# A change to a kernel

A Trainium2 kernel in raw Bass. Each change is traced through the code before it is run; then its result is given, and at the end why.

## The inputs

From the reference program:

~~~python
D_MODEL = 1024
BATCH = 1
SEQ = 256
DEPTH = 1
CHUNK = 64
EXPAND = 2
E_A = EXPAND * D_MODEL // 2
E_B = EXPAND * D_MODEL // 2
A_GROUPS = 8
A_BLOCK = 128
B_GROUPS = 8
CONV_WIDTH = 31
PLE_DIM = 256
NORM_EPS = 1e-6
LN_EPS = 1e-5
N_IN = 3 * E_A + 3 * E_B + 2 * D_MODEL
SPLIT_IDX = [E_A, 2 * E_A, 3 * E_A, 3 * E_A + E_B, 3 * E_A + 2 * E_B,
             3 * E_A + 3 * E_B, 3 * E_A + 3 * E_B + D_MODEL]
HEAD_DIM = 64
N_HEADS_A = 8
N_HEADS_B = 8
D_A = N_HEADS_A * HEAD_DIM
D_B = N_HEADS_B * HEAD_DIM
N_IDX_HEADS = 8
IDX_DIM = 64
D_RNN = 512
N_RNN_BLOCKS = 8
RNN_BLOCK = D_RNN // N_RNN_BLOCKS
CONV_WIDTH_2 = 4
LRU_C = 8.0
D_FF = 4 * D_MODEL
MOBA_BLOCK = 256
MOBA_TOPK = 3
DSA_MAX_TOPK = 256
Q_BLOCK = 128
N_BUCKETS = 32
MAX_DISTANCE = 128
N_BRANCHES = 3
N_ATTN_HEADS = N_HEADS_A + N_HEADS_B
EPS = 1e-6
NEG = -1e30
D_IN = sum(IN_SPLITS)
IN_OFFSETS = tuple(int(o) for o in np.cumsum(IN_SPLITS)[:-1])
_drawn_inputs = setup_inputs
def setup_inputs(seed=0):
    out = dict(first_inputs(seed))
    for name, value in second_inputs(seed + 1).items():
        if name != "x":
            out[name + "_2"] = value
    return out
def setup_inputs(seed=0):
    import zlib
    import numpy as np
    out = dict(_drawn_inputs(seed))
    spreads = {}
    factors = {'b_in': 3.315,
     'a_ln_g': 3.936,
     'a_ln_b': 6.404,
     'b_conv_b': 4.24,
     'b_gn_g': 3.392,
     'b_gn_b': 6.577,
     'ple_norm_g': 9.977,
     'b_r_2': 8.0,
     'b_i_2': 7.289,
     'a_bs': 2.895}
    for name, (base, spread) in spreads.items():
        noise = np.random.default_rng([zlib.crc32(name.encode()), seed]).standard_normal(out[name].shape)
        drawn = base * np.exp(spread * noise) if base else spread * noise
        out[name] = __import__('jax').numpy.asarray(drawn.astype(out[name].dtype))
    for name, factor in factors.items():
        out[name] = (out[name] * factor).astype(out[name].dtype)
    return out
~~~

## The kernel

This version passes the check below. Parts that the changes do not touch are left out, as marked.

~~~python
import numpy as np
import concourse.bass as bass
from concourse import mybir
from contextlib import ExitStack
F32 = mybir.dt.float32
F32R = mybir.dt.float32r
ALU = mybir.AluOpType
ACT = mybir.ActivationFunctionType
P = 128
S = 256
D = 1024
KD = D // P
NR = S // P
# ... lines 14 to 16 left out
DH = 64
HEADS = 8
# ... lines 19 to 28 left out
UW = 2048
SLOTS = 3
LRU_C = 8.0
C_BIN, C_NORM, C_CONVB, C_GNG, C_GNB, C_PLE, C_FIN, C_MIX = 0, 64, 72, 80, 88, 96, 104, 112
# ... lines 33 to 46 left out
FIRST = {}
for _c, (_kind, _j) in enumerate(UNITS):
    if _j == 0:
        FIRST[_kind] = _c
# ... lines 51 to 55 left out
POOL_WORDS = 1024
# ... lines 57 to 78 left out
def block_program(nc, I, onehot, causal, scratch, out):
    ctx = ExitStack()
    with ctx:
# ... lines 82 to 90 left out
        b_hi, b_lo = sb("b_hi", [P, KD, S], F32R), sb("b_lo", [P, KD, S], F32R)
        c_hi, c_lo = sb("c_hi", [P, NT, S], F32R), sb("c_lo", [P, NT, S], F32R)
        xT = sb("xT", [P, KD, S])
        abc = sb("abc", [P, 3 * UW])
        x_rows = abc[:, 0:UW].rearrange("p (r n) -> p r n", r=NR)
        v_rows = x_rows
        mix = abc[:, 0:UW].rearrange("p (t s) -> p t s", t=KD)
        gate_a = mix
        xn = abc[:, UW:2 * UW].rearrange("p (t s) -> p t s", t=KD)
        u_act = abc[:, UW:2 * UW].rearrange("p (t s) -> p t s", t=KD)
        gate_b = u_act
        conv = abc[:, 2 * UW:3 * UW].rearrange("p (t s) -> p t s", t=KD)
        sq1 = conv
        gates2 = abc[:, :].rearrange("p (t s) -> p t s", t=3 * KD)
        xcc = abc[:, 0:1024].rearrange("p (t s) -> p t s", t=NT)
        lru_r = abc[:, 1024:2048].rearrange("p (t s) -> p t s", t=NT)
        lru_i = abc[:, 2048:3072].rearrange("p (t s) -> p t s", t=NT)
        lru_a = abc[:, 3072:4096].rearrange("p (t s) -> p t s", t=NT)
# ... lines 109 to 114 stand in the diff
        qi = reg_d[:, 0:1024].rearrange("p (t s) -> p t s", t=NT)
        ki = reg_d[:, 1024:1280]
        score = reg_d[:, 1280:1664]
        keep = reg_d[:, 1664:2048]
        z = [reg_d[:, 0:384], reg_d[:, 384:768]]
        reg_e = sb("reg_e", [P, UW])
# ... lines 121 to 126 left out
        heads_sb = reg_e[0:32, 1808:1808 + P]
        qa = reg_e[:, 0:1024].rearrange("p (t s) -> p t s", t=NT)
        ka = reg_e[:, 1024:2048].rearrange("p (t s) -> p t s", t=NT)
# ... lines 130 to 137 stand in the diff
        kb = reg_f[:, 1024:2048].rearrange("p (t s) -> p t s", t=NT)
        relu_t = [reg_f[:, 0:384], reg_f[:, 384:768]]
        reg_w = sb("reg_w", [P, UW])
# ... lines 141 to 145 left out
        fin_bc = reg_w[:, 0:1024]
# ... lines 147 to 157 left out
        ones_r = ones[:, :].bitcast(F32R)
# ... lines 159 to 170 left out
        r_col = sb("r_col", [P, NR])
        wi = sb("wi", [P, NR, HEADS])
        top8 = sb("top8", [P, NR, HEADS])
        ssq = sb("ssq", [P, NR])
        rinv = sb("rinv", [P, NR])
        rstd = sb("rstd", [P, NR])
        diag = tmp[:, 1, 0:S].rearrange("p (r n) -> p r n", r=NR)
        table_probe = sb("table_probe", [1, 1])
        bn = sb("bn", [P, NR, 4, 6])
        mv = sb("mv", [P, NR, 2])
# ... lines 181 to 186 stand in the diff
        rr = sb("rr", [P, 16, NR])
        sums = ctx.enter_context(nc.psum_tensor("sums", [P, 4, 512], F32))
        U = [sums[:, i, :] for i in range(SLOTS)]
        M = [ctx.enter_context(nc.psum_tensor(f"misc{i}", [P, 512], F32)) for i in range(4)] + [sums[:, 3, :]]
        names = """loaded0 loaded1 loaded2 wiT_ready wi_T wi_ready x_loaded0 x_loaded1 vec_loaded vec2_loaded early_loaded
            late_loaded consts hi_ready lo_ready multiplied act_drained dve_drained vchain achain
# ... lines 193 to 196 left out
            ya_lo yb_hi yb_lo mg_hi mg_lo x1_hi x1_lo sq_ready ms_ready r1_std gate_sig x2_ready
            b2_hi b2_lo sq12 ms2_ready s2_std s3_pre s3_std rb_ready rcol_T rcol_ready gfree dots
            relu_done sc_step bias_rows_T rv_ready heads_ready sq_summed y_mm pool_lo_ready scratch_stored
# ... lines 200 to 207 stand in the diff
        bias_reloaded = [sems["bias_reloaded0"], sems["bias_reloaded1"]]
        Sm = sems
        block = ctx.enter_context(nc.Block())
        def unit_words(c):
            kind = UNITS[c][0]
            return {"ple": 1024, "ple2": 1024}.get(kind, UW)
        def ring_view(ring, c):
            kind = UNITS[c][0]
            if kind == "ki":
                return ring[:, c % SLOTS, :].rearrange("p (k n) -> p k n", k=KD)[:, :, 0:DH + HEADS]
            return ring[:, c % SLOTS, 0:unit_words(c)]
        off1 = {"u": 0, "v": 1024, "za": 2048, "ab": 3072, "ag": 4096, "zb": 5120, "ga": 6144, "gb": 7168}
        off2 = {"qa": 0, "ka": 512, "va": 1024, "qb": 1536, "kb": 2048, "vb": 2560, "qi": 3072, "ki": 3584,
                "wi": 3648, "xc": 3656, "yc": 4168, "g2": 4680}
# ... lines 222 to 266 left out
        def _(sy):
# ... lines 268 to 270 left out
            def load(c):
                if c >= SLOTS:
                    sy.wait_ge(Sm["lo_ready"], lo_count(c - SLOTS))
                    if shared(c - SLOTS):
                        sy.wait_ge(Sm["pool_lo_ready"], pool_count(c - SLOTS))
# ... lines 276 to 283 left out
                sy.dma_start(dst, unit_source(c)).then_inc(loaded[c % SLOTS], 16)
            for c in range(LOOP0):
# ... lines 286 to 290 left out
                if c == 1:
                    sy.dma_start(ws_rows, I["a_ws"][0].rearrange("g i j -> i g j")).then_inc(Sm["early_loaded"], 16)
                    sy.dma_start(bs_bc, I["a_bs"][0].partition_broadcast(P)).then_inc(Sm["early_loaded"], 16)
                    sy.dma_start(bias_v, I["b_in"][:, 1024:2048]).then_inc(Sm["early_loaded"], 16)
                    sy.dma_start(p_rows, I["p"][0, 0].rearrange("(r p) k -> p r k", p=P)
                                 ).then_inc(Sm["early_loaded"], 16)
                if c == FIRST["pb"] + 1:
                    sy.wait_ge(Sm["yb_ready"], 4)
                    sy.dma_start(causal_sb, causal).then_inc(Sm["late_loaded"], 16)
                    sy.dma_start(onehot_sb, onehot).then_inc(Sm["late_loaded"], 16)
                    sy.dma_start(relb_sb, I["rel_bias_2"]).then_inc(Sm["late_loaded"], 16)
                    sy.wait_ge(Sm["gfree"], 1)
# ... lines 303 to 307 left out
                if c == FIRST["wo"]:
                    sy.wait_ge(Sm["pv_mm"], 2 * HEADS)
                    sy.dma_start(fin_bc, I["final_norm_g_2"].partition_broadcast(P)).then_inc(Sm["late_loaded"], 16)
                if c == FIRST["gate"]:
                    sy.wait_ge(Sm["rv_ready"], 2)
                    sy.dma_start(scratch, rv_sb.rearrange("p (a u) -> p a u", a=1).to_broadcast([P, P // COPIES, BW])
                                 ).then_inc(Sm["scratch_stored"], 16)
                    sy.wait_ge(Sm["scratch_stored"], 16)
                if c == FIRST["gate"] + 1:
                    load_bias(sy, 0)
                    load_bias(sy, 1)
            with sy.Fori(0, LOOP_PAIRS // PAIRS_A_TURN) as i:
                for q in range(PAIRS_A_TURN):
                    for half in range(2):
                        c = LOOP0 + 2 * q + half
                        sy.wait_ge(Sm["lo_ready"], 6 * i + lo_count(c - SLOTS))
                        if half == 0:
# ... lines 325 to 329 left out
                        sy.dma_start(dst, src).then_inc(loaded[c % SLOTS], 16)
            c = LOOP0 + 2 * LOOP_PAIRS
            sy.wait_ge(Sm["lo_ready"], lo_count(c - SLOTS))
# ... lines 333 to 339 stand in the diff
        @block.gpsimd
        def _(gp):
            for t, val in ((ident, 0.0), (ones, 1.0), (o128, 1.0 / P), (o1024, 1.0 / D)):
                gp.memset(t[:, :], val).then_inc(Sm["consts"], 1)
            gp.memset(sel_var[:, :, :], 0.0).then_inc(Sm["consts"], 1)
            gp.memset(sel_bc[:, :, :], 0.0).then_inc(Sm["consts"], 1)
            gp.wait_ge(Sm["consts"], 6)
            gp.affine_select(out=ident[:, :], in_=ident[:, :], compare_op=ALU.not_equal, fill=1.0, base=0,
                             pattern=[[-1, P]], channel_multiplier=1).then_inc(Sm["consts"], 1)
            gp.affine_select(out=sel_var[:, :, :], in_=sel_var[:, :, :], compare_op=ALU.not_equal, fill=1.0 / P,
                             base=0, pattern=[[1, NT], [-1, NT]], channel_multiplier=0).then_inc(Sm["consts"], 1)
# ... lines 351 to 356 stand in the diff
                    gp.memset(w_gates, 0.0).then_inc(Sm["gfree"], 1)
                if shared(c):
                    gp.wait_ge(Sm["hi_ready"], c + 1)
                    for w0 in (0, POOL_WORDS) if pool_alone(c) else (POOL_WORDS,):
                        cols = slice(w0, w0 + POOL_WORDS)
                        gp.tensor_tensor(wlo[:, c % SLOTS, cols], raw[:, c % SLOTS, cols],
                                         whi[:, c % SLOTS, cols].bitcast(F32), ALU.subtract
                                         ).then_inc(Sm["pool_lo_ready"], 1)
                if FIRST["out"] + 2 < c <= FIRST["out"] + 5:
                    n = c - FIRST["out"] - 2
                    gp.wait_ge(Sm["sq_ready"], n + 1)
                    if n > 1:
                        gp.wait_ge(Sm["sq_summed"], n - 1)
                    gp.tensor_tensor(sq1[:, 0:2, :], sq1[:, 0:2, :], sq1[:, 2 * n:2 * n + 2, :], ALU.add
# ... lines 371 to 374 left out
                if kind == "ag":
                    gp.wait_ge(Sm["act_drained"], c - 1)
# ... lines 377 to 381 left out
                elif kind == "za":
                    gp.wait_ge(Sm["act_drained"], c - 1)
                    gp.tensor_tensor(u_act[:, 2 * j:2 * j + 2, :], u_act[:, 2 * j:2 * j + 2, :],
                                     tmp[:, (8 + j) % 3, :].rearrange("p (t s) -> p t s", t=2), ALU.mult
                                     ).then_inc(Sm["u_gated"], 1)
            for n in range(1, 4):
                gp.wait_ge(Sm["sq1_done"], n + 1)
                if n > 1:
                    gp.wait_ge(Sm["sq1_summed"], n - 1)
                gp.tensor_tensor(sq1[:, 0:2, :], sq1[:, 0:2, :], sq1[:, 2 * n:2 * n + 2, :], ALU.add
                                 ).then_inc(Sm["sq1_summed"], 1)
                gp.wait_ge(Sm["sq2_done"], n + 1)
                if n > 1:
                    gp.wait_ge(Sm["sq2_summed"], n - 1)
                gp.tensor_tensor(sq2[:, 0:2, :], sq2[:, 0:2, :], sq2[:, 2 * n:2 * n + 2, :], ALU.add
                                 ).then_inc(Sm["sq2_summed"], 1)
            gp.wait_ge(Sm["km_ready"], 2)
            for h in range(HEADS):
                wait_bias(gp, h // 2)
                if h >= 2:
                    gp.wait_ge(Sm["z_ready"], h - 1)
                bt = bias_t[:, (h // 2) % 2, h % 2, :]
                gp.tensor_tensor(bkm[h % 2][:, 0:S], bt, keep[:, 0:S], ALU.add).then_inc(Sm["bkm_ready"], 1)
                gp.tensor_tensor(bkm[h % 2][:, S:S + P], bt[:, P:S], keep[:, S:S + P], ALU.add
                                 ).then_inc(Sm["bkm_ready"], 1)
                if h % 2:
                    pair = h // 2 + 2
                    gp.wait_ge(Sm["bkm_ready"], 2 * (h + 1))
                    load_bias(gp, pair)
            for pair in range(6, 8):
                gp.wait_ge(Sm["z_ready"], 2 * (pair - 1))
                load_bias(gp, pair)
        @block.scalar
        def _(act):
            chain = [0]
            def link(ins):
                chain[0] += 1
                ins.then_inc(Sm["achain"], 1)
                act.wait_ge(Sm["achain"], chain[0])
# ... lines 421 to 427 left out
            for r in range(NR):
                act.wait_ge(Sm[f"x_loaded{r}"], 16)
                act.activation(abc[:, 2 * UW + D * r:2 * UW + D * (r + 1)], x_rows[:, r, :], ACT.Square,
                               accum_out=ssq[:, r:r + 1]).then_inc(Sm["ssq_ready"], 1)
            act.wait_ge(Sm["rinv_ready"], 1)
            act.activation(rstd[:, :], rinv[:, :], ACT.Sqrt).then_inc(Sm["rstd_ready"], 1)
            hi(0)
            for k in range(KD):
                act.wait_ge(Sm["xn_ready"], k + 1)
                act.activation(a_hi[:, k, :], xn[:, k, :], ACT.Copy).then_inc(Sm["in_hi"], 1)
            hi(1)
            def drain_tiles(c, dst, func, col):
                act.wait_ge(Sm["multiplied"], c + 1)
                for n in range(2):
                    ins = act.activation(dst(n), U[c % SLOTS][:, S * n:S * n + S], func,
                                         bias=vec[:, col + n:col + n + 1])
# ... lines 444 to 447 left out
            def take_tmp():
# ... lines 449 to 452 left out
                elif n >= 11:
                    act.wait_ge(Sm["u_gated"], n - 10)
                return n % 3
            def gn_square(b):
                act.wait_ge(Sm["d_ready"], 2 * (b + 1))
                act.activation(gn_sq, conv[:, 4 * b:4 * b + 4, :], ACT.Square).then_inc(Sm["gsq_ready"], 1)
            def gn_std(b):
                act.wait_ge(Sm["gvar_ready"], b + 1)
                act.activation(gs, M[2][0:NT, 0:S], ACT.Sqrt, bias=LN_EPS).then_inc(Sm["gstd_ready"], 1)
            def gn_silu(b):
                act.wait_ge(Sm["hn_ready"], 2 * (b + 1))
                for t in range(4 * b, 4 * b + 4):
                    act.activation(conv[:, t, :], conv[:, t, :], ACT.Silu, bias=vec[:, C_GNB + t:C_GNB + t + 1],
                                   scale=vec[:, C_GNG + t:C_GNG + t + 1]).then_inc(Sm["silu_ready"], 1)
            for c in range(1, FIRST["pa"] + 1):
# ... lines 468 to 497 left out
                if c == 2:
                    act.wait_ge(Sm["pT_ready"], 1)
                    act.activation(c_hi[:, 0:2, :], M[4][:, :].rearrange("p (k s) -> p k s", k=2), ACT.Copy
# ... lines 501 to 506 stand in the diff
                        act.wait_ge(Sm["wsT_ready"], h + 1)
                        ins = act.activation(wsT[:, 4 * h:4 * h + 4, :],
                                             M[h][:, :].rearrange("p (g i) -> p g i", g=4), ACT.Copy)
                        ins.then_inc(Sm["wsT_sb"], 1)
                if c == FIRST["u"] + 1:
                    act.wait_ge(Sm["vvar_ready"], 1)
                    act.activation(rstd[:, :], rinv[:, :], ACT.Sqrt).then_inc(Sm["vstd_ready"], 1)
                if kind == "zb":
                    act.wait_ge(Sm["y_a"], j + 1)
                    act.activation(b_hi[:, 2 * j:2 * j + 2, :], mix[:, 2 * j:2 * j + 2, :], ACT.Copy
# ... lines 517 to 536 left out
            for j in range(4):
                hi(FIRST["pb"] + 2 + j)
                act.wait_ge(Sm["mg_added"], j + 1)
# ... lines 540 to 542 left out
            act.wait_ge(Sm["lam_abs"], 1)
            act.activation(sp[:, 1, :], sp[:, 0, :], ACT.Exp, scale=-1.0).then_inc(Sm["lam_exp"], 1)
# ... lines 545 to 556 left out
            act.activation(r3_bc[:, :], M[4][:, 0:S], ACT.Sqrt, bias=EPS).then_inc(Sm["r1_std"], 1)
# ... lines 558 to 561 left out
            for j in range(4):
# ... lines 563 to 569 left out
                act.activation(sq1[:, 2 * j:2 * j + 2, :], xT[:, 2 * j:2 * j + 2, :], ACT.Square
                               ).then_inc(Sm["sq1_done"], 1)
                for k in (2 * j, 2 * j + 1):
                    ins = act.activation(sq2[:, k, :], xT[:, k, :], ACT.Square, scale=vec[:, C_FIN + k:C_FIN + k + 1])
                ins.then_inc(Sm["sq2_done"], 1)
# ... lines 575 to 583 left out
            def exps(h):
                act.wait_ge(Sm["z_ready"], h + 1)
                for r, cols in ((1, slice(0, S)), (0, slice(S, S + P))):
                    act.activation(z[h % 2][:, cols], z[h % 2][:, cols], ACT.Exp, bias=nmx[:, h, r:r + 1],
                                   accum_out=rs[:, h, r:r + 1]).then_inc(Sm["exp_done"], 1)
# ... lines 589 to 597 left out
            for c in range(FIRST["qi"] + 1, FIRST["pc2"] + 1):
# ... lines 599 to 607 left out
                if c == LRU_AT + 1:
                    for t in range(NT):
                        act.wait_ge(Sm["ri_ready"], t + 1)
                        act.activation(lru_r[:, t, :], M[t][:, 0:S], ACT.Sigmoid, bias=vec2[:, D_BR + t:D_BR + t + 1])
                        act.activation(lru_i[:, t, :], M[t][:, S:2 * S], ACT.Sigmoid,
                                       bias=vec2[:, D_BI + t:D_BI + t + 1]).then_inc(Sm["ri_act"], 1)
# ... lines 614 to 645 left out
            for j in range(6):
                if j < 4:
                    hi(FIRST["pc2"] + 3 + j)
                if j >= 4:
                    for half in range(2):
                        n = 2 * (j - 4) + half
                        act.wait_ge(Sm["mg_added"], 4 + n + 1)
                        act.activation(b_hi[:, 2 * n:2 * n + 2, :], merged[:, 2 * n:2 * n + 2, :], ACT.Copy,
                                       scale=0.5).then_inc(Sm["m2_hi"], 1)
# ... lines 655 to 677 left out
            def hi_at(slot, count_loaded, count_mult):
                act.wait_ge(loaded[slot], count_loaded)
                act.wait_ge(Sm["multiplied"], count_mult)
                act.activation(whi[:, slot, :], raw[:, slot, :], ACT.Copy).then_inc(Sm["hi_ready"], 1)
            def loop_body(i, last=False):
                for q in range(PAIRS_A_TURN):
                    for half in range(2):
                        c = LOOP0 + 2 * q + half
                        n = c + 2
                        if not (last and n > LOOP0 + 6):
                            hi_at(n % SLOTS, 32 * i + 16 * (n // SLOTS + 1), 6 * i + (n - SLOTS + 1))
                        if half == 1:
                            act.wait_ge(Sm["multiplied"], 6 * i + c)
                            act.wait_ge(Sm["h_lo"], 3 * i + q + 1)
                            act.activation(tmp[:, 0, :].rearrange("p (t s) -> p t s", t=2), sums[:, 2:4, S:2 * S],
                                           ACT.Copy).then_inc(Sm["act_drained"], 1)
                            act.wait_ge(Sm["sq_up"], 3 * i + q + 2)
                            b = 2 * ((q + 1) % 3)
                            act.activation(b_hi[:, b:b + 2, :], tmp[:, 1, :].rearrange("p (t s) -> p t s", t=2),
                                           ACT.Copy).then_inc(Sm["h_hi"], 1)
            with act.Fori(0, LOOP_PAIRS // PAIRS_A_TURN - 1) as i:
                loop_body(i)
# ... lines 700 to 710 stand in the diff
            def link(ins):
                chain[0] += 1
                ins.then_inc(Sm["vchain"], 1)
                ve.wait_ge(Sm["vchain"], chain[0])
            def col(t, n):
                return t[:, n:n + 1]
            def lo(c):
# ... lines 718 to 720 left out
                dst, src, part = ring_view(wlo, c), ring_view(raw, c), ring_view(whi, c)
                if shared(c):
                    dst, src, part = (ap[:, 0:UW - POOL_WORDS] for ap in (dst, src, part))
                ve.tensor_tensor(dst, src, part.bitcast(F32), ALU.subtract).then_inc(Sm["lo_ready"], 1)
            def split_lo(dst, src, part, done):
                ve.tensor_tensor(dst, src, part.bitcast(F32), ALU.subtract).then_inc(Sm[done], 1)
# ... lines 727 to 760 left out
            def conv_taps(n):
                for _ in range(n):
# ... lines 763 to 773 left out
                    if k == 0:
                        ve.wait_ge(Sm["h_ready"], pair + 2)
                        ve.tensor_scalar(dst, h_pad[:, t, 0:S], col(w_conv, t), col(vec, C_CONVB + t),
                                         ALU.mult, ALU.add).then_inc(Sm["tap"], 1)
                    else:
                        ve.scalar_tensor_tensor(dst, h_pad[:, t, k:k + S], col(w_conv, k * KD + t), acc,
                                                ALU.mult, ALU.add).then_inc(Sm["tap"], 1)
# ... lines 781 to 871 left out
                ve.tensor_tensor(dst, two(U[c % SLOTS][:, :]), by, ALU.mult).then_inc(Sm["dve_drained"], 1)
# ... lines 873 to 900 left out
                ve.tensor_tensor(tiles, tiles, two(tmp[:, j % 3, :]), ALU.add).then_inc(Sm["mg_added"], 1)
# ... lines 902 to 908 left out
            ve.scalar_tensor_tensor(sp[:, 0, :], lam, -1.0, lam, ALU.mult, ALU.max).then_inc(Sm["lam_abs"], 1)
# ... lines 910 to 925 left out
                ve.tensor_scalar(sp[:, 7, :], sp[:, 6, :], -LRU_C, None, ALU.mult).then_inc(Sm["lam_ready"], 1)
# ... lines 927 to 933 left out
                ve.tensor_tensor(tiles, tiles, two(U[c % SLOTS][:, :]), ALU.add).then_inc(Sm["dve_drained"], 1)
# ... lines 935 to 959 left out
            for j in range(4):
# ... lines 961 to 973 left out
                ve.tensor_tensor(tiles, tiles, two(tmp[:, j % 3, :]), ALU.add).then_inc(Sm["x2_ready"], 1)
# ... lines 975 to 978 left out
            ve.tensor_tensor(r8_bc[:, :], M[0][:, 0:S], r8_bc[:, :], ALU.add).then_inc(Sm["s3_pre"], 1)
# ... lines 980 to 985 left out
            def score_step(h):
                ve.wait_ge(Sm["relu_done"], h + 1)
                for r, cols in ((1, slice(0, S)), (0, slice(S, S + P))):
# ... lines 989 to 992 left out
                    else:
                        ve.wait_ge(Sm["sc_step"], 2 * h - (r == 1))
                        ve.scalar_tensor_tensor(score[:, cols], relu_t[h % 2][:, cols], wi[:, r, h:h + 1],
                                                score[:, cols], ALU.mult, ALU.add).then_inc(Sm["sc_step"], 1)
            topk = [0]
            def top_rounds(n):
                for _ in range(n):
# ... lines 1000 to 1002 left out
                    for r, v in views:
                        ve.wait_ge(Sm["km_step"], 4 * i - (r == 1)) if i else ve.wait_ge(Sm["sc_step"], 18)
                        ve.max(top8[:, r, :], v).then_inc(Sm["km_step"], 1)
                    for r, v in views:
                        ve.wait_ge(Sm["km_step"], 4 * i + 2 - (r == 1))
                        ve.match_replace(v, top8[:, r, :], v, TAKEN).then_inc(Sm["km_step"], 1)
            def logits(h):
# ... lines 1010 to 1020 left out
                for r, cols, b in ((1, slice(0, S), b1), (0, slice(S, S + P), b0)):
                    ve.tensor_tensor_reduce(out=z[h % 2][:, cols], in0=M[h % 2][:, cols], in1=b, scale=1.0,
                                            scalar=-3.4e38, op0=ALU.add, op1=ALU.max, accum_out=mx[:, h, r:r + 1]
                                            ).then_inc(Sm["mx_ready"], 1)
                ve.wait_ge(Sm["mx_ready"], 2 * (h + 1))
                ve.tensor_scalar(nmx[:, h, :], mx[:, h, :], -1.0, None, ALU.mult).then_inc(Sm["z_ready"], 1)
            def normalise(h):
                ve.wait_ge(Sm["exp_done"], 2 * (h + 1))
                link(ve.reciprocal(rr[:, h, :], rs[:, h, :]))
                for r, cols in ((1, slice(0, S)), (0, slice(S, S + P))):
                    ve.tensor_scalar(z[h % 2][:, cols], z[h % 2][:, cols], rr[:, h, r:r + 1], None, ALU.mult
# ... lines 1032 to 1035 left out
            for c in range(FIRST["qi"] + 1, FIRST["pc2"] + 1):
                kind, j = UNITS[c - 1]
                lo(c + 2)
                d = c - 1
# ... lines 1040 to 1056 stand in the diff
                                             None, ALU.mult).then_inc(Sm["wi_ready"], 1)
                    drain(d, xc[:, 2 * j:2 * j + 2, TAPS2 - 1:TAPS2 - 1 + S], bc)
                elif kind == "yc":
                    drain(d, two(tmp[:, j, :]), bc)
                elif kind in ("kb", "ka", "qb", "qa"):
                    dst = {"kb": kb, "ka": ka, "qb": qb, "qa": qa}[kind]
                    if kind == "qa" and j == 0:
# ... lines 1064 to 1066 left out
                elif kind in ("vb", "va"):
                    dst = vb if kind == "vb" else va
                    ve.wait_ge(Sm["multiplied"], d + 1)
                    for r in range(NR):
                        ins = ve.tensor_scalar(dst[:, r, S * j:S * j + S], U[d % SLOTS][:, S * r:S * r + S],
                                               r_col[:, r:r + 1], None, ALU.mult)
# ... lines 1073 to 1079 left out
                if kind == "qi" and j == 1:
                    ve.wait_ge(Sm["s2_std"], 1)
                    link(ve.reciprocal(r2_bc[:, :], r2_bc[:, :]))
                    for k in range(KD):
                        ve.scalar_tensor_tensor(xT[:, k, :], xT[:, k, :], col(vec, C_FIN + k), r2_bc[:, :],
                                                ALU.mult, ALU.mult).then_inc(Sm["x3_ready"], 1)
# ... lines 1086 to 1088 left out
                if c == IDX_AT + 4:
                    for r, cols in ((1, slice(0, S)), (0, slice(S, S + P))):
                        ve.wait_ge(Sm["sc_step"], 16)
                        ve.wait_ge(Sm["late_loaded"], 16 * 7)
                        ve.scalar_tensor_tensor(score[:, cols], score[:, cols], IDX_SCALE, causal_sb[:, cols],
                                                ALU.mult, ALU.add).then_inc(Sm["sc_step"], 1)
                if kind == "xc" and j == 1:
                    ve.wait_ge(Sm["xcc_ready"], 1)
                    ve.wait_ge(Sm["dve_drained"], drained_count(d))
                    for k in range(TAPS2):
                        for t in range(NT):
# ... lines 1100 to 1103 left out
                            else:
                                ve.wait_ge(Sm["xcc_ready"], NT * (k - 1) + t + 2)
                                ve.scalar_tensor_tensor(xcc[:, t, :], xc[:, t, k:k + S],
                                                        col(vec2, D_CW2 + NT * k + t), xcc[:, t, :], ALU.mult,
                                                        ALU.add).then_inc(Sm["xcc_ready"], 1)
                if TOP_AT <= c < TOP_AT + 4:
                    top_rounds(KEEP // 8 // 4)
                if c == TOP_AT + 4:
                    ve.wait_ge(Sm["km_step"], 4 * (KEEP // 8))
# ... lines 1113 to 1145 left out
            for n in range(6):
# ... lines 1147 to 1162 left out
                if kind != "pc2":
                    for half in range(2):
                        t = 4 * j + 2 * half
                        tiles = merged[:, t:t + 2, :]
                        if half == 0:
                            ve.wait_ge(Sm["vchain"], chain[0])
# ... lines 1169 to 1173 left out
                        else:
                            ins.then_inc(Sm["mg_added"], 1)
                    if kind == "pa2":
                        for half in range(2):
                            t = 4 * j + 2 * half
                            ve.wait_ge(Sm["m2_hi"], 2 * j + half + 1)
# ... lines 1180 to 1182 left out
                else:
                    ve.wait_ge(Sm["vchain"], chain[0])
                    ve.wait_ge(Sm["dve_drained"], drained_count(c))
                lo(c + 3)
            for j in range(4):
# ... lines 1188 to 1190 left out
                if j == 0:
                    ve.wait_ge(Sm["x3_ready"], KD)
                ve.tensor_tensor(tiles, tiles, two(U[c % SLOTS][:, :]), ALU.add).then_inc(Sm["dve_drained"], 1)
# ... lines 1194 to 1204 left out
            ve.reciprocal(rr[:, 0, :], rinv[:, :]).then_inc(Sm["r4_ready"], 1)
# ... lines 1206 to 1213 left out
            def relu_squares(drained, summed, count, slot):
                ve.wait_ge(Sm["act_drained"], drained)
                ve.tensor_tensor(two(tmp[:, 0, :]), sums[:, 2:4, 0:S], two(tmp[:, 0, :]), ALU.add
                                 ).then_inc(Sm["up_summed"], 1)
                ve.wait_ge(Sm["up_summed"], summed)
# ... lines 1219 to 1221 left out
            def loop_body(i, last=False):
                for q in range(PAIRS_A_TURN):
                    for half in range(2):
                        c = LOOP0 + 2 * q + half
                        if half == 1:
                            relu_squares(3 * i + (act0 + q + 1), 3 * i + (q + 1), 3 * i + (q + 2), (q + 1) % 3)
                        n = c + 2
                        if not (last and n > LOOP0 + 6):
# ... lines 1230 to 1232 left out
                                             ).then_inc(Sm["lo_ready"], 1)
            with ve.Fori(0, LOOP_PAIRS // PAIRS_A_TURN - 1) as i:
                loop_body(i)
# ... lines 1236 to 1261 stand in the diff
                return pe.transpose(dst, src[:, r, P * k:P * k + P], ident[:, :])
            def begin(c):
                pe.wait_ge(Sm["lo_ready"], lo_count(c))
# ... lines 1265 to 1295 left out
            def arriving(units, h, l, arrive, early=6, between=None):
                def tile_products(c, k):
                    hs, ls = slot3w(whi, c % SLOTS, KD), slot3w(wlo, c % SLOTS, KD)
                    for n in range(2):
                        dst, cols = U[c % SLOTS][:, S * n:S * n + S], slice(P * n, P * n + P)
# ... lines 1301 to 1319 left out
            def arrival(hi_done, lo_done, tiles_each=1, before=0):
                def arrive(k, part):
                    pe.wait_ge(Sm[lo_done if part else hi_done], before + k // tiles_each + 1)
                return arrive
            def rows_out(c, h, l, bias=None):
                begin(c)
# ... lines 1326 to 1333 stand in the diff
            def vectors_T(tile, n, at):
                pe.transpose(M[4][:, at:at + n], vec_rows[0:n, tile, :], ident[0:n, 0:n]).then_inc(Sm["vecs_T"], 1)
            for r in range(NR):
# ... lines 1337 to 1351 left out
            def conv_mean(b):
                pe.wait_ge(Sm["tap"], TAPS * NT * (b + 1))
                if b == 0:
                    pe.wait_ge(Sm["mix_ready"], KD)
# ... lines 1356 to 1375 left out
            for c in range(FIRST["pa"]):
                kind, j = UNITS[c]
                if kind == "v":
                    if j == 0:
                        pe.wait_ge(Sm["bv_lo"], 1)
# ... lines 1381 to 1498 left out
            def values(t):
                v, head = (vb, 2 * t) if t < PAIRS // 2 else (va, 2 * t - HEADS)
                cols = [slice(DH * (head + n), DH * (head + n) + DH) for n in range(2)]
# ... lines 1502 to 1507 left out
                for n, q in enumerate(halves):
                    pe.matmul(M[4][q, a + P:a + S], v[:, 1, cols[n]], pT[n][:, S:S + P], start=False, stop=True
# ... lines 1510 to 1519 left out
            for c in range(FIRST["ki"], FIRST["pc2"]):
                kind, j = UNITS[c]
                if kind in ("vb", "va"):
                    rows_out(c, b_hi, b_lo)
                elif kind == "ki":
                    begin(c)
                    product(U[c % SLOTS][0:DH + HEADS, 0:S], weights(c % SLOTS, KD, 0, DH + HEADS), tiles(b_hi, b_lo), KD
# ... lines 1527 to 1533 stand in the diff
                        ins = pe.matmul(M[3][:, r:r + 1], r_bc[0:1, P * r:P * r + P], ones[0:1, 0:1], start=True,
                                        stop=True)
# ... lines 1536 to 1542 stand in the diff
                    ins.then_inc(Sm["wi_T"], 1)
                if IDX_AT <= c < IDX_AT + 4:
                    if c == IDX_AT + 1:
                        pe.wait_ge(Sm["wi_ready"], NR)
                    if c == IDX_AT:
                        pe.wait_ge(Sm["dve_drained"], drained_count(FIRST["ki"]))
                    dots(c - IDX_AT)
                if c == LRU_AT:
                    pe.wait_ge(Sm["relu_done"], HEADS)
# ... lines 1552 to 1599 left out
            def down_block(slot, h0, first, last):
                wh = whi[:, slot, :].rearrange("p (k n) -> p k n", k=2)
                wl = wlo[:, slot, :].rearrange("p (k n) -> p k n", k=2)
                for r in range(NR):
                    rows = slice(P * r, P * r + P)
                    for half in range(2):
                        cols = slice(512 * half, 512 * half + 512)
                        dst = M[2 * r + half][:, :]
                        for k in range(2):
                            hh, hl = b_hi[:, h0 + k, rows], b_lo[:, h0 + k, rows]
                            pe.matmul(dst, hh, wh[:, k, cols], start=first and k == 0, stop=False,
                                      skip_group_check=True)
# ... lines 1612 to 1619 stand in the diff
            def pairs(i, first=False):
                for q in range(PAIRS_A_TURN):
                    c = LOOP0 + 2 * q
                    pe.wait_ge(Sm["lo_ready"], 6 * i + lo_count(c))
                    if not (first and q == 0):
                        pe.wait_ge(Sm["up_summed"], 3 * i + q)
# ... lines 1626 to 1667 left out
~~~

## The check

Each version is built for the chip and then run in the instruction-level simulator with its race detector on. The run must end, and the outputs must be finite and agree with the reference within bounds. A version can fail by a data race, a semaphore race, a deadlock, NaN or inf, wrong values, a read of memory that it has not written, or a refusal by the build. The simulator fills memory that was never written with NaN and refuses most reads of bytes that still belong to an earlier tile. The race detector takes semaphore waits and drains, with what follows from them, as order. Queue order serves between TensorE's matmuls and transposes, except in the row-tile case below; on another engine it does not order a compute instruction's write after an earlier compute instruction's read, whatever the distance. It also counts as data races, when nothing orders them, two engines on one PSUM bank and 32-partition quadrant, reads included; two matmuls from different row tiles of one tiling mode into one bank and quadrant; and two Pool instructions in which different Q7 cores both read or both write the same 16 partitions, the cores being counted from each operand's start partition. A wait on an engine's compute instruction covers its earlier compute instructions. Most reads of SBUF or PSUM bytes last written under another tensor's name are refused, padding included.

## Change 1, to the kernel above

~~~diff
--- before.py
+++ after.py
@@ -109,6 +109,7 @@
         lru_b = abc[:, 4096:5120].rearrange("p (t s) -> p t s", t=NT)
         y_rows = abc[:, 0:UW].rearrange("p (r n) -> p r n", r=NR)
         y_sq = abc[:, UW:UW + D]
+        y_g = abc[:, 2 * UW:2 * UW + D].rearrange("p (r n) -> p r n", r=NR)
         reg_d = sb("reg_d", [P, KD * (S + PAD)])
         h_pad = reg_d[:, :].rearrange("p (t s) -> p t s", t=KD)
         sq2 = reg_d[:, 0:UW].rearrange("p (t s) -> p t s", t=KD)
@@ -130,8 +131,8 @@
         x4_rows = reg_e[:, :].rearrange("p (r n) -> p r n", r=NR)
         reg_f = sb("reg_f", [P, UW])
         bias_v = reg_f[0:1, 0:1024]
-        bias_hi = b_hi[0:1, 0:4, :].rearrange("p t s -> p (t s)")
-        bias_lo = b_lo[0:1, 0:4, :].rearrange("p t s -> p (t s)")
+        bias_rows = b_hi[:, 0:4, :].rearrange("p t s -> p (t s)")
+        bias_hi, bias_lo = bias_rows[0:1, :], bias_rows[32:33, :]
         p_rows = reg_f[:, 1024:1536].rearrange("p (r k) -> p r k", r=NR)
         merged = reg_f[:, :].rearrange("p (t s) -> p t s", t=KD)
         qb = reg_f[:, 0:1024].rearrange("p (t s) -> p t s", t=NT)
@@ -181,6 +182,7 @@
         gs, gr = r2_bc[0:NT, :], r8_bc[0:NT, :]
         wiT = r3_bc[DH:DH + HEADS, :]
         sp = sb("sp", [P, 8, NT])
+        fin_sq = sp[:, 0, :]
         mx = sb("mx", [P, 16, NR])
         nmx = sb("nmx", [P, 16, NR])
         rs = sb("rs", [P, 16, NR])
@@ -200,8 +202,8 @@
             bias_loaded0 bias_loaded1 xcc_ready ri_ready ri_act lru_act lru_dve yc_act g_act
             km_ready bkm_ready s_mm z_ready exp_done p_ready t_mm pT_copied pv_mm o_hi o_lo yc_hi
             yc_lo m2_hi m2_lo x4_hi x4_lo x4T x4_copied r4_ssq r4_ready sq_up h_hi h_lo fin_y
-            fin_ssq fin_inv fin_std fin_out stored bias_reloaded0 bias_reloaded1 mg_added km_step
-            mx_ready up_summed x3_ready u_gated bv_hi bv_lo mix_ready sq1_done sq2_done sq1_summed sq2_summed s2_ready r2_done lam_abs lam_exp lam_ready""".split()
+            fin_ssq fin_inv fin_std fin_out fin_act fin_g stored bias_reloaded0 bias_reloaded1 mg_added km_step
+            mx_ready up_summed x3_ready u_gated bv_zero bv_hi bv_lo mix_ready sq1_done sq2_done sq1_summed sq2_summed s2_ready r2_done lam_abs lam_exp lam_ready""".split()
         sems = {n: sem(n) for n in names}
         loaded = [sems["loaded0"], sems["loaded1"], sems["loaded2"]]
         bias_loaded = [sems["bias_loaded0"], sems["bias_loaded1"]]
@@ -333,7 +335,7 @@
             sy.dma_start(slot3(raw, c % SLOTS, 2), w_down[:, FF // S - 1, :, :]).then_inc(loaded[c % SLOTS], 16)
             for n in range(2 * NR):
                 r, cols = n // 2, slice(512 * (n % 2), 512 * (n % 2) + 512)
-                sy.wait_ge(Sm["fin_out"], n + 1)
+                sy.wait_ge(Sm["fin_act" if n % 2 else "fin_out"], r + 1)
                 sy.dma_start(out[0].rearrange("(r p) d -> r p d", p=P)[r][:, cols], y_rows[:, r, cols]
                              ).then_inc(Sm["stored"], 16)
             sy.wait_ge(Sm["stored"], 16 * 2 * NR)
@@ -351,6 +353,7 @@
             gp.affine_select(out=sel_bc[:, :, :], in_=sel_bc[:, :, :], compare_op=ALU.not_equal, fill=1.0, base=0,
                              pattern=[[-1, NT], [0, P]], channel_multiplier=1).then_inc(Sm["consts"], 1)
             gp.memset(h_pad[:, :, 0:PAD], 0.0).then_inc(Sm["h_ready"], 1)
+            gp.memset(bias_rows.bitcast(F32), 0.0).then_inc(Sm["bv_zero"], 1)
             for c in range(FIRST["gate"] + 1):
                 if c == FIRST["pa"] + 4:
                     gp.wait_ge(Sm["yb_ready"], 4)
@@ -501,6 +504,7 @@
                                    ).then_inc(Sm["pT_hi"], 1)
                 if c == 4:
                     act.wait_ge(Sm["early_loaded"], 64)
+                    act.wait_ge(Sm["bv_zero"], 1)
                     act.activation(bias_hi, bias_v, ACT.Copy).then_inc(Sm["bv_hi"], 1)
                 if c == 7:
                     for h in range(2):
@@ -700,11 +704,17 @@
             loop_body(LOOP_PAIRS // PAIRS_A_TURN - 1, last=True)
             act.activation(table_probe[:, :], ones[0:1, 0:1], ACT.Sqrt)
             for r in range(NR):
-                act.wait_ge(Sm["fin_y"], r + 1)
-                act.activation(y_sq, y_rows[:, r, :], ACT.Square, accum_out=ssq[:, r:r + 1]
-                               ).then_inc(Sm["fin_ssq"], 1)
+                for half in range(2):
+                    n = 2 * r + half
+                    act.wait_ge(Sm["fin_y"], n + 1)
+                    act.activation(y_sq[:, 512 * half:512 * half + 512], y_rows[:, r, 512 * half:512 * half + 512],
+                                   ACT.Square, accum_out=fin_sq[:, n:n + 1]).then_inc(Sm["fin_ssq"], 1)
                 act.wait_ge(Sm["fin_inv"], r + 1)
                 act.activation(rstd[:, r:r + 1], rinv[:, r:r + 1], ACT.Sqrt).then_inc(Sm["fin_std"], 1)
+                act.wait_ge(Sm["fin_std"], r + 1)
+                act.wait_ge(Sm["fin_g"], r + 1)
+                act.activation(y_rows[:, r, 512:1024], y_g[:, r, :], ACT.Copy, scale=rstd[:, r:r + 1]
+                               ).then_inc(Sm["fin_act"], 1)
         @block.vector
         def _(ve):
             chain = [0]
@@ -1040,17 +1050,17 @@
                 if kind == "qi":
                     drain(d, qi[:, 2 * j:2 * j + 2, :], bc)
                 elif kind == "ki":
-                    ve.wait_ge(Sm["rcol_T"], 1)
-                    ve.tensor_copy(r_col[:, :], M[3][:, 0:NR]).then_inc(Sm["rcol_ready"], 1)
-                    ve.wait_ge(Sm["rcol_ready"], 1)
                     ve.wait_ge(Sm["multiplied"], d + 1)
                     for half in range(2):
                         ve.tensor_tensor(ki[DH * half:DH * half + DH, :], U[d % SLOTS][0:DH, 0:S], r_bc[0:DH, :],
-                                         ALU.mult).then_inc(Sm["rcol_ready"], 1)
+                                         ALU.mult)
                     ve.tensor_copy(wiT, U[d % SLOTS][DH:DH + HEADS, 0:S]).then_inc(Sm["dve_drained"], 1)
                 elif kind == "xc":
                     if j == 0:
                         ve.memset(xc[:, :, 0:TAPS2 - 1], 0.0).then_inc(Sm["xcc_ready"], 1)
+                        ve.wait_ge(Sm["rcol_T"], 1)
+                        ve.tensor_copy(r_col[:, :], M[3][:, 0:NR]).then_inc(Sm["rcol_ready"], 1)
+                        ve.wait_ge(Sm["rcol_ready"], 1)
                         ve.wait_ge(Sm["wi_T"], 1)
                         for r in range(NR):
                             ve.tensor_scalar(wi[:, r, :], M[3][:, HEADS * (r + 1):HEADS * (r + 2)], r_col[:, r:r + 1],
@@ -1236,26 +1246,24 @@
             loop_body(LOOP_PAIRS // PAIRS_A_TURN - 1, last=True)
             ve.wait_ge(Sm["r4_ready"], 1)
             ve.wait_ge(Sm["x4_copied"], 4)
-            for r in range(NR):
-                ve.wait_ge(Sm["y_mm"], r + 1)
-                for half in range(2):
-                    cols = slice(512 * half, 512 * half + 512)
-                    ins = ve.scalar_tensor_tensor(y_rows[:, r, cols], M[2 * r + half][:, :], rr[:, 0, r:r + 1],
-                                                  x4_rows[:, r, cols], ALU.mult, ALU.add)
-                    if half == 0:
-                        chain[0] += 1
-                        ins.then_inc(Sm["vchain"], 1)
-                ins.then_inc(Sm["fin_y"], 1)
             ve.wait_ge(Sm["late_loaded"], 16 * 8)
             for r in range(NR):
-                ve.wait_ge(Sm["fin_ssq"], r + 1)
+                for half in range(2):
+                    n, cols = 2 * r + half, slice(512 * half, 512 * half + 512)
+                    ve.wait_ge(Sm["y_mm"], n + 1)
+                    ve.scalar_tensor_tensor(y_rows[:, r, cols], M[n][:, :], rr[:, 0, r:r + 1],
+                                            x4_rows[:, r, cols], ALU.mult, ALU.add).then_inc(Sm["fin_y"], 1)
+                ve.wait_ge(Sm["fin_y"], 2 * r + 2)
+                ve.tensor_tensor(y_g[:, r, :], y_rows[:, r, 512:1024], fin_bc[:, 512:1024], ALU.mult
+                                 ).then_inc(Sm["fin_g"], 1)
+                ve.wait_ge(Sm["fin_ssq"], 2 * r + 2)
+                link(ve.tensor_tensor(ssq[:, r:r + 1], fin_sq[:, 2 * r:2 * r + 1], fin_sq[:, 2 * r + 1:2 * r + 2],
+                                      ALU.add))
                 link(ve.tensor_scalar(rinv[:, r:r + 1], ssq[:, r:r + 1], 1.0 / D, EPS, ALU.mult, ALU.add))
                 ve.reciprocal(rinv[:, r:r + 1], rinv[:, r:r + 1]).then_inc(Sm["fin_inv"], 1)
                 ve.wait_ge(Sm["fin_std"], r + 1)
-                for half in range(2):
-                    cols = slice(512 * half, 512 * half + 512)
-                    ve.scalar_tensor_tensor(y_rows[:, r, cols], y_rows[:, r, cols], rstd[:, r:r + 1],
-                                            fin_bc[:, cols], ALU.mult, ALU.mult).then_inc(Sm["fin_out"], 1)
+                ve.scalar_tensor_tensor(y_rows[:, r, 0:512], y_rows[:, r, 0:512], rstd[:, r:r + 1],
+                                        fin_bc[:, 0:512], ALU.mult, ALU.mult).then_inc(Sm["fin_out"], 1)
         @block.tensor
         def _(pe):
             def rows_T(src, k, r, dst):
@@ -1326,8 +1334,7 @@
                 for r in range(NR):
                     dst = U[c % SLOTS][:, S * r:S * r + S]
                     if bias is not None:
-                        for n, part in enumerate((bias_hi, bias_lo)):
-                            pe.matmul(dst, ones_r[0:1, :], part[:, bias], start=n == 0, stop=False)
+                        pe.matmul(dst, ones_r, bias_rows[:, bias], start=True, stop=False)
                     ins = product(dst, row_tiles(h, l, r), weights(c % SLOTS, KD, 0, S), KD, first=bias is None)
                 ins.then_inc(Sm["multiplied"], 1)
             pe.wait_ge(Sm["consts"], 9)
@@ -1527,7 +1534,7 @@
                             ).then_inc(Sm["multiplied"], 1)
                 else:
                     columns(c, b_hi, b_lo)
-                if c == FIRST["ki"]:
+                if c == FIRST["ki"] + 1:
                     pe.wait_ge(Sm["rb_ready"], 1)
                     pe.wait_ge(Sm["x2_ready"], 4)
                     for r in range(NR):
@@ -1536,7 +1543,6 @@
                     ins.then_inc(Sm["rcol_T"], 1)
                 if c == FIRST["ki"] + 1:
                     pe.wait_ge(Sm["dve_drained"], drained_count(FIRST["ki"]))
-                    pe.wait_ge(Sm["rcol_ready"], 1)
                     for r in range(NR):
                         ins = pe.transpose(M[3][:, HEADS * (r + 1):HEADS * (r + 2)], wiT[:, P * r:P * r + P],
                                            ident[DH:DH + HEADS, DH:DH + HEADS])
@@ -1612,8 +1618,8 @@
                             pe.matmul(dst, hl, wh[:, k, cols], start=False, stop=False, skip_group_check=True)
                             ins = pe.matmul(dst, hh, wl[:, k, cols], start=False, stop=last and k == 1,
                                             skip_group_check=True)
-                    if last:
-                        ins.then_inc(Sm["y_mm"], 1)
+                        if last:
+                            ins.then_inc(Sm["y_mm"], 1)
                 if not last:
                     ins.then_inc(Sm["multiplied"], 1)
             arriving([UP0], a_hi, a_lo, arrival("x4_hi", "x4_lo"), between=residual_T)
~~~

### Trace

1. Hunks in order.
 - New view `y_g` = abc words 4096 to 5119.
 - `bias_rows` = b_hi[:, 0:4, :] as [128, 1024]; `bias_hi` is row 0, and `bias_lo` moves from b_lo to b_hi row 32.
 - `fin_sq` = sp[:, 0, :], [128, 4].
 - Names `fin_act`, `fin_g`, `bv_zero` are added.
 - The sync engine's stores wait on `fin_out` for n even and `fin_act` for n odd, value r + 1.
 - Pool zeroes `bias_rows`; ScalarE waits for `bv_zero` before `bias_hi`.
 - ScalarE squares per half and writes the second output half itself.
 - VectorE: the `r_col` copy moves from kind "ki" to "xc" j == 0; the `ki` writes lose their increments.
 - VectorE tail: per-half `y_mm` and `fin_y`, `y_g` product, sum of two partial sums.
 - PE: one K = 128 bias matmul replaces two K = 1 matmuls.
 - PE: the r_col matmuls into M[3] move from unit ki to ki + 1; `pe.wait_ge(Sm["rcol_ready"], 1)` is removed.
 - PE: `y_mm` is incremented per half.

2. Bias product. Does every one of the 128 rows hold a defined value? `gp.memset(bias_rows.bitcast(F32), 0.0)` covers 128 x 1024 words under the name b_hi. Row 0 then gets the rounded bias from ScalarE and row 32 gets the remainder from VectorE. With ones in all 128 rows of `ones_r`, each output element is hi + lo + 126 zeros, which equals the old pair. The output is [128, 256], inside one bank, and `start=True` appears once, followed by `product(..., first=False)`. Arithmetic closes.

3. Order on b_hi. ScalarE: `act.wait_ge(Sm["bv_zero"], 1)` stands directly before the `bias_hi` write, so row 0 comes after the zeroes. The subtraction reads `bias_hi`, so its wait must concern `bv_hi`, though that line is left out; `bv_hi` follows `bv_zero`. PE waits `bv_lo` at the first v unit, which carries all three writes. The later write of b_hi[:, 2j:2j+2] under kind "zb" sits behind `y_a` on ScalarE, as row 0 did before; PE runs in order, so its v matmuls are complete by any later PE increment. The VectorE output starts at partition 32 while its two inputs start at partition 0. The Trainium skill's hang rule on VectorE concerns two SBUF inputs starting in different quadrants, which is not the case here.

4. PE around unit ki. At c = ki the block now does only the product, with `multiplied`. At c = ki + 1 the PE stream is: `columns(c, ...)` with its `multiplied`, wait `rb_ready`, wait `x2_ready` 4, two matmuls into M[3][:, 0:1] and M[3][:, 1:2], the last with `rcol_T` += 1, then wait `dve_drained` at drained_count(ki), then two transposes into M[3][:, 8:16] and M[3][:, 16:24], the last with `wi_T` += 1.

5. VectorE around the same units. Iteration c = ki + 1 (d = ki): waits `multiplied`, writes `ki` twice, copies `wiT` with `dve_drained` += 1. It no longer needs `rcol_T`, so no cycle with the later PE matmuls appears. In iteration "xc" j == 0: memset of xc, `ve.wait_ge(Sm["rcol_T"], 1)`, `ve.tensor_copy(r_col[:, :], M[3][:, 0:NR])`, own wait `rcol_ready` 1, then `ve.wait_ge(Sm["wi_T"], 1)` and the `wi` products.
 The three `ki`/`wiT` instructions share the engine, and the wait on `dve_drained` covers the earlier two, so the dropped increments on `ki` lose nothing visible.

6. Is the copy out of M[3] ordered against the two transposes into M[3]? Copy before transposes: it would need PE to wait on something VectorE increments at or after the copy. PE's remaining wait is `dve_drained` at drained_count(ki), incremented by the `wiT` copy one iteration earlier, before the r_col copy. A line that would do the job, `pe.wait_ge(Sm["rcol_ready"], 1)`, is the removed one. Transposes before copy: VectorE would need `wi_T`, but that wait stands after the copy; before it there is only `rcol_T`, which is raised before the transposes.

7. Could another wait close it? `lo(c + 2)` reuses the slot of unit c - 1, so at most it needs unit d multiplied. If xc 0 is unit ki + 1, that increment precedes the r_col matmuls. Only if xc 0 came two units or more after ki + 1 would an earlier drain wait on a `multiplied` behind the transposes. The unit list is left out; the placement of the wi transposes one unit after ki, with their consumer at xc 0, fits xc 0 = ki + 1.

8. Do distinct columns save it? The copy reads columns 0 and 1, the transposes write columns 8 to 23, all in the one 2 KiB bank M[3] and in all four quadrants. The Trainium skill's PSUM page says two engines on one bank and quadrant collide whatever the addresses, so different columns give no protection. The check counts this as a data race. In timing, too, `rcol_T` releases VectorE just as PE proceeds to the transposes, its `dve_drained` condition probably already met.

9. Tail, `y_mm`. The last down block raises it after M[0], M[1], M[2], M[3], values 1 to 4; VectorE waits n + 1 before reading M[n], while PE is on a later bank. No conflict.

10. Tail, `y_rows`. For r = 0: `fin_y` 1, 2; ScalarE squares halves and raises `fin_ssq` to 2; VectorE sums after `fin_ssq` 2, links, computes rinv, `fin_inv` 1; ScalarE gives `fin_std` 1. ScalarE overwrites the second half after `fin_g` 1, behind the VectorE read into `y_g`, and its own squares are covered by its wait on `fin_std`. VectorE overwrites the first half after `fin_ssq` 2. For r = 1 the values are 4, 4, 2, 2, 2, and `y_g` uses its second 512 words. Reuse of `y_sq` follows ScalarE's wait on its own `fin_std` 1.

11. Tail values and stores. The result is (y·g)·rstd against (y·rstd)·g, a rounding difference only. Stores: n = 0 waits `fin_out` 1, n = 1 `fin_act` 1, n = 2 and 3 value 2. `fin_sq` reuses sp under its own name, long after the lambda work.

12. Weighing. The bias and tail changes close on the printed lines. The M[3] copy against the wi transposes is left without any order once the `rcol_ready` wait is gone, and it is met well before the tail. The one reservation is the hidden unit order. The forecast is a data race on PSUM bank M[3] between VectorE's `r_col` copy and PE's transposes.

Verdict before the run: it fails with a data race (chance of passing: 7 in 100).

### Result

The version failed with a data race.

~~~text
PsumBankConflict: PSUM bank conflict (core 0): PE WRITE(misc3) and the earlier DVE READ(misc3) both use PSUM bank 7, partitions 0-31, and nothing orders them: the earlier instruction is DVE instruction #461 and engine PE is only synchronized with DVE instructions through #458.
Prior Instruction I-2364 : DVE TensorCopy wait:S[rcol_T]>=1 out=[dt.float32@s_r_col_set:[[2, 128], [1, 2]]] in=[dt.float32@misc3_set:[[512, 128], [1, 2]]]  update:S[rcol_ready]++1
Current Instruction I-5999 :  PE Matmult wait:S[dve_drained]>=19 out=[dt.float32@misc3_set+8:[[512, 128], [1, 8]]] in=[dt.float32@s_ident_set+8256:[[128, 8], [1, 8]], dt.float32@s_r3_bc_set+16384:[[256, 8], [1, 128]]] start_tensor_calc=True stop_tensor_calc=True is_transpose=True tile_size=(32, 128) tile_position=(64, 0) 
  Fi
~~~

## Trying a fix

Step 6 found it: DVE #461, the `r_col` copy updating `rcol_ready`, reads misc3; PE's I-5999, a `wi` transpose, waits only for `dve_drained` 19, covering #458. The deleted `rcol_ready` wait must return before the transposes; the moved matmuls and copy can stay.

~~~diff
--- before.py
+++ after.py
@@ -1544,4 +1544,5 @@
                 if c == FIRST["ki"] + 1:
                     pe.wait_ge(Sm["dve_drained"], drained_count(FIRST["ki"]))
+                    pe.wait_ge(Sm["rcol_ready"], 1)
                     for r in range(NR):
                         ins = pe.transpose(M[3][:, HEADS * (r + 1):HEADS * (r + 2)], wiT[:, P * r:P * r + P],
~~~

PE now starts both transposes after the M[3] copy completes. The copy needs `rcol_T`, raised earlier in the same PE unit, so no direct cycle arises; the report calls the DVE read earlier, which suggests that it needs nothing behind the transposes. `rcol_ready` reaches 1, now its only increment. Left-out waits for a higher count, or a fault in the rewritten tail that the first race hid, remain the risks. They look smaller than the evidence for the repair. Chance of passing: 85 in 100.

The patched version passed the check.

The run confirms that the restored wait orders the VectorE copy before PE's transposes; it was not run on a chip. The patch cures the fault with one wait of the original kernel. The overlap that it takes away, of the copy with the transposes, is the fault itself; the moved matmuls and the moved copy stay. "must return" is too strong: waiting for `wi_T` before the copy would order the reported pair too, though not the two row tiles.

## Why change 1 failed

The rule comes from the check and the message, and the Trainium skill's PSUM page agrees: two engines may not use one bank and quadrant together, whatever the columns.

That wait covers a second pair as well (its removal was not tested alone). The r_col matmuls read `r_bc[0:1, ...]`, likely row tile 0, while the transposes read `wiT` from partition 64. Both write M[3], and across row tiles of one tiling mode neither the check nor the skill accepts queue order. Because the copy waits for `rcol_T`, the wait on `rcol_ready` puts the transposes after those matmuls too.

On a chip. The PSUM page describes `PSUM_COLLISION` and wrong read data when the accesses overlap. Whether they overlap on a given run was not run.

The trace in hindsight. The forecast was right, and steps 6 and 8 decided it. Step 7 names only an earlier drain as the wait that could close the race, for xc 0 two units or more after ki + 1. That leaves out a case of its own premise: if `lo(c + 2)` needs unit d multiplied, xc 0 one unit after ki + 1 would already put the copy behind the transposes. The omission does not change the forecast. Step 7 also rested on the left-out unit list; the message settles that no hidden wait orders the pair. Step 3 inferred the left-out `bv_hi` wait, which these runs do not test alone. The trace missed the second hazard: the r_col matmuls (likely source partition 0) and the transposes (source partition 64) use different row tiles in one bank. The patched version keeps both in M[3] and orders them through `rcol_ready`.

To carry over. When a PE wait on a reader's semaphore is removed, list every pair it ordered in that PSUM bank and quadrant: the other engine's accesses against the next PE writes, and also earlier PE writes from another row tile, which queue order does not cover.
